# A change to a kernel

A Trainium2 kernel in Tile for eight cores. Each change is traced through the code before it is run; then its result is given, and at the end why.

## The inputs

From the reference program:

~~~python
D_MODEL = 1024
BATCH = 1
SEQ = 1024
DEPTH = 1
SSM_WIDTH = D_MODEL // 4
SSM_GROUP = 16
SSM_GROUPS = SSM_WIDTH // SSM_GROUP
SSM_STATE = 64
RET_HEAD_DIM = 64
RET_WIDTH = D_MODEL // 4
RET_HEADS = RET_WIDTH // RET_HEAD_DIM
RET_CHUNK = 128
ATT_HEAD_DIM = 64
ATT_WIDTH = D_MODEL // 2
ATT_HEADS = ATT_WIDTH // ATT_HEAD_DIM
DILATED_BRANCHES = ((128, 1), (512, 4), (2048, 16))
ATT_BLOCK = 128
MIX_WIDTH = SSM_WIDTH + RET_WIDTH + ATT_WIDTH
IN_WIDTH = SSM_WIDTH + 4 * RET_WIDTH + 3 * ATT_WIDTH
D_FF = 4 * D_MODEL
DEEPNORM_ALPHA = (2 * DEPTH) ** 0.25
DEEPNORM_BETA = (8 * DEPTH) ** -0.25
LN_EPS = 1e-5
DT_MIN = 1e-3
DT_MAX = 1e-1
kernel_name = "hymba_s5_retnet_longnet_deepnorm"
_first_inputs = setup_float32
_narrow_inputs = setup_float32
~~~

The reference program's inputs, by name, type and shape, before any split over the cores:

~~~text
x: bfloat16 [1, 1024, 1024]
w_in: bfloat16 [1, 1024, 2816]
ssm_lambda_re: bfloat16 [1, 16, 64]
ssm_lambda_im: bfloat16 [1, 16, 64]
ssm_b_re: bfloat16 [1, 16, 64, 16]
ssm_b_im: bfloat16 [1, 16, 64, 16]
ssm_c_re: bfloat16 [1, 16, 16, 64]
ssm_c_im: bfloat16 [1, 16, 16, 64]
ssm_d: bfloat16 [1, 256]
ssm_log_dt: bfloat16 [1, 16]
ssm_w_glu: bfloat16 [1, 256, 256]
ssm_b_glu: bfloat16 [1, 256]
ssm_out_norm: bfloat16 [1, 256]
ret_out_norm: bfloat16 [1, 256]
attn_out_norm: bfloat16 [1, 512]
w_out: bfloat16 [1, 1024, 1024]
ln1_w: bfloat16 [1, 1024]
ln1_b: bfloat16 [1, 1024]
mlp_w1: bfloat16 [1, 1024, 4096]
mlp_w2: bfloat16 [1, 4096, 1024]
ln2_w: bfloat16 [1, 1024]
ln2_b: bfloat16 [1, 1024]
~~~

## The kernel

This version passes the check below.

~~~python
import math
import ml_dtypes
import numpy as np
import concourse.bass as bass
from concourse import mybir
bf = mybir.dt.bfloat16
f32 = mybir.dt.float32
AF = mybir.ActivationFunctionType
OP = mybir.AluOpType
AX = mybir.AxisListType
GROUPS = [list(range(8))]
ALPHA = 2.0 ** 0.25
EPS = 1e-5
NEG = -1e30
NW2A = 8
TWO_PI = 2.0 * math.pi
MAGIC = 1.5 * 2.0 ** 23
def input_shard_spec():
    return {}
def _consts():
    i = np.arange(128)
    cols = {}
    eye = np.eye(128)
    q, k = i[:, None], i[None, :]
    prev = np.where(128 + q - k <= 128, -(128.0 + q - k), NEG)
    diag = np.where(q >= k, -(q - k).astype(float), NEG)
    par = np.where((q >= k) & (q % 2 == k % 2), -8.0 * (q - k), NEG)
    cols["eye"] = eye
    cols["att"] = np.concatenate([prev, diag, par], axis=1)
    x = np.arange(240)
    cols["w1h"] = (x[None, :] == (i // 8 + 112)[:, None]).astype(float)
    x = np.arange(192)
    cols["w2h"] = (x[None, :] == (i // 2 + 64)[:, None]).astype(float)
    x = np.arange(136)
    cols["zh"] = (x[None, :] == (8 * (i % 16) + 7)[:, None]).astype(float)
    x = np.arange(130)
    cols["zh2"] = (x[None, :] == (2 * (i % 64) + 1)[:, None]).astype(float)
    cols["m8"] = (np.arange(8)[None, :] == (i % 8)[:, None]).astype(float)
    cols["m2"] = (np.arange(2)[None, :] == (i % 2)[:, None]).astype(float)
    cols["n8"] = (np.arange(8)[None, :] == (i // 16)[:, None]).astype(float)
    cols["n2"] = (np.arange(2)[None, :] == (i // 64)[:, None]).astype(float)
    cols["blk"] = ((i[:, None] // 32) == (i[None, :] // 32)).astype(float) / 64.0
    cols["blk4"] = ((i[:, None] // 32) == np.arange(4)[None, :]).astype(float) / 64.0
    cols["ones"] = np.ones((128, 2))
    cols["rep"] = (i[:, None] == (i[None, :] % 32)).astype(float)
    cols["cmask"] = ((i[:, None] // 16) == np.arange(2)[None, :]).astype(float)
    off, o = {}, 0
    for n, a in cols.items():
        off[n] = (o, a.shape[1])
        o += a.shape[1]
    cb = np.concatenate(list(cols.values()), axis=1).astype(ml_dtypes.bfloat16)
    fc = {}
    fc["rdiff"] = np.where(k >= q, (k - q).astype(float), 1e6)
    fc["xi"] = np.broadcast_to(i[None, :] + 1.0, (128, 128))
    fc["zeta"] = (127.0 - i)[:, None]
    fc["j"] = np.broadcast_to(np.r_[np.arange(9.0), np.arange(7.0, -1.0, -1.0)][None, :], (128, 17))
    fc["mq"] = np.where(i < 64, 0.125, 0.0)[:, None]
    fc["mr"] = np.where(i < 64, 0.0, 0.125)[:, None]
    fc["c"] = np.broadcast_to(np.arange(128.0)[None, :], (128, 128))
    foff, o = {}, 0
    for n, a in fc.items():
        foff[n] = (o, a.shape[1])
        o += a.shape[1]
    cf = np.concatenate(list(fc.values()), axis=1).astype(np.float32)
    per = np.zeros((8, 4), np.float32)
    for p in range(8):
        lg = np.log(np.float32(1.0) - np.float32(2.0) ** np.float32(-5.0 - p // 2))
        per[p] = [lg, 2.0 ** -(p + 1.0), np.exp(np.float32(128.0) * lg), 4.0 * 2.0 ** -(p + 1.0)]
    return cb, off, cf, foff, per
def kernel(tc, ins, outs):
    nc = tc.nc
    V, S, P, T = nc.vector, nc.scalar, nc.gpsimd, nc.tensor
    out = outs[0]
    cb_np, cbo, cf_np, cfo, per_np = _consts()
    cb_d = nc.inline_tensor(cb_np, name="cb_tab")
    cf_d = nc.inline_tensor(cf_np, name="cf_tab")
    per_d = nc.inline_tensor(per_np, name="per_tab")
    from contextlib import ExitStack
    ET = mybir.EngineType
    with ExitStack() as es:
        cp = es.enter_context(tc.sbuf_pool(name="keep", bufs=1))
        early_cm = tc.sbuf_pool(name="early", bufs=1)
        ep_ = early_cm.__enter__()
        pp = es.enter_context(tc.psum_pool(name="ps", bufs=1))
        es.enter_context(tc.manual_schedule(engines={ET.PE, ET.DVE, ET.Activation}))
        def keep(shape, dt, name):
            return cp.tile(shape, dt, name=name)
        def early(shape, dt, name, tag=None, bufs=1):
            return ep_.tile(shape, dt, tag=tag or name, bufs=bufs, name=name)
        def psum(shape, dt=f32, tag="B"):
            return pp.tile(shape, dt, tag="ps" + tag, bufs={"A": 3, "B": 2}.get(tag, 1), name="ps")
        x = ins["x"][0]
        w_in = ins["w_in"][0].rearrange("(k p) c -> p k c", p=128)
        pid_a = nc.scalar.partition_id()
        pid_g = nc.gpsimd.partition_id()
        pid_s = nc.sync.partition_id()
        cb = keep([128, cb_np.shape[1]], bf, "cb")
        nc.sync.dma_start(out=cb[:, 0:128], in_=cb_d[:, 0:128])
        def C(n, a=0, b=None):
            o, w = cbo[n]
            return cb[:, o + a:o + (w if b is None else b)]
        xin = []
        for b in range(4):
            t = early([128, 2, 1024], bf, "xin", bufs=4)
            nc.sync.dma_start(out=t[:], in_=x[256 * b:256 * b + 256, :].rearrange("(b p) f -> p b f", p=128))
            xin += [t[:, 0, :], t[:, 1, :]]
        wz = early([128, 8, 384], bf, "wz")
        half = pid_a // 2
        lam = early([128, 2], bf, "lam")
        ldt = early([128, 1], bf, "ldt")
        cf = early([128, cf_np.shape[1]], f32, "cf")
        for g in range(2):
            nc.scalar.dma_start(out=ldt[64 * g:64 * g + 64, :], in_=ins["ssm_log_dt"][0:1, bass.ds(pid_a * 2 + g, 1)].to_broadcast([64, 1]))
        nc.scalar.dma_start(out=lam[:, 0:1], in_=ins["ssm_lambda_re"][0].rearrange("g n -> (g n)")[bass.ds(pid_a * 128, 128)].rearrange("(p o) -> p o", o=1))
        nc.scalar.dma_start(out=lam[:, 1:2], in_=ins["ssm_lambda_im"][0].rearrange("g n -> (g n)")[bass.ds(pid_a * 128, 128)].rearrange("(p o) -> p o", o=1))
        nc.scalar.dma_start(out=cf[:], in_=cf_d[:, :])
        for j in range(3):
            nc.scalar.dma_start(out=wz[:, :, 128 * j:128 * j + 64], in_=w_in[:, :, bass.ds(pid_a * 64 + 1280 + 512 * j, 64)])
            if j < 2:
                nc.scalar.dma_start(out=wz[:, :, 128 * j + 64:128 * j + 128], in_=w_in[:, :, bass.ds(half * 64 + 256 + 256 * j, 64)])
        nc.gpsimd.dma_start(out=wz[:, :, 320:352], in_=w_in[:, :, bass.ds(pid_g * 32 + 768, 32)])
        nc.gpsimd.dma_start(out=wz[:, :, 352:384], in_=w_in[:, :, bass.ds(pid_g * 32, 32)])
        per = keep([128, 4], f32, "per")
        nc.gpsimd.dma_start(out=per[:], in_=per_d[bass.ds(pid_g, 1), :].to_broadcast([128, 4]))
        braw = early([128, 2, 16], bf, "braw")
        craw = early([32, 2, 64], bf, "craw")
        dsk = early([32, 1], bf, "dsk")
        for ri, (bn, cn) in enumerate((("ssm_b_re", "ssm_c_re"), ("ssm_b_im", "ssm_c_im"))):
            nc.gpsimd.dma_start(out=braw[:, ri, :], in_=ins[bn][0, bass.ds(pid_g * 2, 2)].rearrange("g p h -> (g p) h"))
            nc.gpsimd.dma_start(out=craw[:, ri, :], in_=ins[cn][0, bass.ds(pid_g * 2, 2)].rearrange("g h p -> (g h) p"))
        nc.gpsimd.dma_start(out=dsk[:], in_=ins["ssm_d"][0, bass.ds(pid_g * 32, 32)].rearrange("(p o) -> p o", o=1))
        def F(n, a=0, b=None):
            o, w = cfo[n]
            return cf[:, o + a:o + (w if b is None else b)]
        bbd = early([128, 2, 32], bf, "bbd")
        V.memset(bbd[:], 0.0)
        cnat = early([32, 2, 2, 64], bf, "cnat")
        nc.sync.dma_start(out=cb[:, 128:], in_=cb_d[:, 128:])
        xo = keep([128, 1024], bf, "xo")
        nc.sync.dma_start(out=xo[:], in_=x[bass.ds(pid_s * 128, 128), :])
        wrg = keep([128, 8, 256], bf, "wrg")
        nc.sync.dma_start(out=wrg[:], in_=w_in[:, :, 1024:1280])
        wglu = keep([128, 2, 256], bf, "wglu")
        bglu = keep([128, 2], bf, "bglu")
        nc.sync.dma_start(out=wglu[:], in_=ins["ssm_w_glu"][0].rearrange("(q s) c -> q s c", s=2))
        nc.sync.dma_start(out=bglu[:], in_=ins["ssm_b_glu"][0].rearrange("(q s) -> q s", s=2))
        nwb = keep([128, 8], bf, "nwb")
        for nm_, a, n in (("attn_out_norm", 0, 4), ("ret_out_norm", 4, 2), ("ssm_out_norm", 6, 2)):
            nc.sync.dma_start(out=nwb[:, a:a + n], in_=ins[nm_][0].rearrange("(q s) -> q s", s=n))
        ln1 = keep([128, 2, 8], bf, "ln1")
        nc.sync.dma_start(out=ln1[:, 0, :], in_=ins["ln1_w"][0].rearrange("(k p) -> p k", p=128))
        nc.sync.dma_start(out=ln1[:, 1, :], in_=ins["ln1_b"][0].rearrange("(k p) -> p k", p=128))
        bulk = []
        def big(dst, src):
            d_ = nc.sync.dma_start(out=dst, in_=src)
            if len(bulk) >= 2:
                tc.add_manual_dep(d_.ins, bulk[-2].ins.name, mybir.DependencyInfo(mybir.DependencyClass.Sync, mybir.DependencyReason.DATA),
                                  reason="two bulk loads in flight")
            bulk.append(d_)
        wo = cp.tile([128, 8, 1024], bf, tag="wo", name="wo")
        w_out = ins["w_out"][0]
        big(wo[:, 4:6, :], w_out[256:512, :].rearrange("(q s) c -> q s c", s=2))
        big(wo[:, 6:8, :], w_out[0:256, :].rearrange("(q s) c -> q s c", s=2))
        big(wo[:, 0:4, :], w_out[512:1024, :].rearrange("(q s) c -> q s c", s=4))
        w1 = keep([128, 8, 4096], bf, "w1")
        w1d = ins["mlp_w1"][0].rearrange("(k p) c -> p k c", p=128)
        for j in range(8):
            big(w1[:, :, 512 * j:512 * j + 512], w1d[:, :, 512 * j:512 * j + 512])
        w2a = keep([128, NW2A, 1024], bf, "w2a")
        w2d = ins["mlp_w2"][0].rearrange("(f p) c -> p f c", p=128)
        for j in range(NW2A // 4):
            big(w2a[:, 4 * j:4 * j + 4, :], w2d[:, 4 * j:4 * j + 4, :])
        send = keep([128, 8, 128], bf, "send")
        sflat = send[:].rearrange("p r t -> p (r t)")
        xT = early([128, 8, 1024], bf, "xT")
        z = [early([128, 1024], bf, "z%d" % c) for c in range(3)]
        zr = early([128, 1024], bf, "zr")
        def do_x(b, on_act):
            tp = psum([128, 8, 128], bf)
            for k in range(8):
                T.transpose(tp[:, k, :], xin[b][:, 128 * k:128 * k + 128], C("eye"))
            (S.copy if on_act else V.tensor_copy)(xT[:, :, 128 * b:128 * b + 128], tp[:])
        def do_z(hb, c, on_act):
            zp = psum([128, 512], tag="po%d" % (1 + c % 2) if hb else "A")
            for k in range(8):
                T.matmul(zp[:], lhsT=wz[:, k, 128 * c:128 * c + 128], rhs=xT[:, k, 512 * hb:512 * hb + 512],
                         start=k == 0, stop=k == 7)
            dst = z[c][:, 512 * hb:512 * hb + 512]
            if c == 0:
                V.tensor_scalar(dst, zp[:], F("mq"), None, OP.mult)
                S.activation(zr[:, 512 * hb:512 * hb + 512], zp[:], AF.Identity, scale=F("mr"))
            elif on_act:
                S.copy(dst, zp[:])
            else:
                V.tensor_copy(dst, zp[:])
        lamf = early([128, 2], f32, "lamf")
        dt = early([128, 1], f32, "dt")
        lt = early([128, 2], f32, "lt")
        th = early([128, 1], f32, "th")
        ang = early([128, 2, 17], f32, "ang")
        trg = early([128, 2, 17], f32, "trg")
        phi = early([128, 1], f32, "phi")
        cang = early([128, 2, 128], f32, "cang")
        rot = early([128, 3, 128], f32, "rot")
        mag = early([128, 17], f32, "mag")
        dmat = early([128, 128], bf, "dmat")
        xi = early([128, 128], bf, "xi")
        zeta = early([128, 1], f32, "zeta")
        abias = early([128, 640], bf, "abias")
        apw = early([128, 2, 17], f32, "apw")
        rho = early([128, 2, 128], f32, "rho")
        fr = early([128, 8], f32, "fr")
        bb = early([128, 2, 32], f32, "bb")
        t32 = early([128, 2, 32], f32, "t32")
        bbb = early([128, 2, 32], bf, "bbb")
        cc = early([128, 2, 32], f32, "cc")
        G = early([128, 2, 12, 32], bf, "G")
        gt = early([128, 4, 9, 32], f32, "gt")
        et = early([128, 2, 8, 32], bf, "et")
        E = early([128, 4, 128], bf, "E")
        tm = early([128, 256], bf, "tm")
        dskf = early([128, 1], f32, "dskf")
        def reduce_angle(dst, src, shape, n):
            k_ = early(shape, f32, "ang" + n)
            V.tensor_scalar(k_[:], src, 1.0 / TWO_PI, MAGIC, OP.mult, OP.add)
            V.tensor_scalar(k_[:], k_[:], MAGIC, None, OP.subtract)
            c1 = 6.28125
            c2 = float(np.float32(TWO_PI - c1))
            V.scalar_tensor_tensor(dst, k_[:], -c1, src, OP.mult, OP.add)
            V.scalar_tensor_tensor(dst, k_[:], -c2, dst, OP.mult, OP.add)
            V.tensor_scalar(dst, dst, 3.141592, -3.141592, OP.min, OP.max)
        def tables_dt():
            S.activation(dt[:], ldt[:], AF.Exp)
            V.tensor_copy(lamf[:], lam[:])
            V.tensor_scalar(lt[:], lamf[:], dt[:], None, OP.mult)
            S.activation(mag[:], F("j"), AF.Exp, scale=lt[:, 0:1])
        def tables_ret():
            S.activation(dmat[:], F("rdiff"), AF.Exp, scale=per[:, 0:1])
            S.activation(xi[:], F("xi"), AF.Exp, scale=per[:, 0:1])
            S.activation(zeta[:], F("zeta"), AF.Exp, scale=per[:, 0:1])
        def tables_angle():
            reduce_angle(th[:], lt[:, 1:2], [128, 1], "a")
            V.tensor_scalar(ang[:, 1, :], F("j"), th[:], None, OP.mult)
            V.tensor_scalar(ang[:, 0, :], F("j"), th[:], math.pi / 2, OP.mult, OP.add)
            reduce_angle(trg[:], ang[:], [128, 2, 17], "b")
            V.tensor_copy(phi[:], trg[:, 1, 8:9])
            V.tensor_scalar(cang[:, 0, :], F("c"), phi[:], math.pi / 2, OP.mult, OP.add)
            V.tensor_scalar(cang[:, 1, :], F("c"), phi[:], None, OP.mult)
            reduce_angle(cang[:], cang[:], [128, 2, 128], "c")
            S.activation(trg[:], trg[:], AF.Sin)
            S.activation(rot[:, 0:2, :], cang[:], AF.Sin)
        def att_tables():
            V.tensor_scalar(abias[:, 0:256], C("att", 0, 256), per[:, 1:2], None, OP.mult)
            V.tensor_scalar(abias[:, 256:512], C("att", 0, 256), per[:, 3:4], None, OP.mult)
            V.tensor_scalar(abias[:, 512:640], C("att", 256, 384), per[:, 1:2], None, OP.mult)
        def tables_small():
            P.tensor_scalar(rot[:, 2, :], rot[:, 1, :], -1.0, None, OP.mult)
            V.tensor_tensor(apw[:], trg[:], mag[:].unsqueeze(1).to_broadcast([128, 2, 17]), OP.mult)
            P.memset(rho[:], 0.0)
            P.tensor_scalar(rho[:], rho[:], mag[:, 8:9], None, OP.add)
            P.memset(rho[:, 1, 0:1], 0.0)
            V.tensor_scalar(fr[:, 0:1], apw[:, 0, 1:2], -1.0, None, OP.add)
            V.tensor_tensor(fr[:, 1:2], lamf[:, 0:1], lamf[:, 0:1], OP.mult)
            V.scalar_tensor_tensor(fr[:, 1:2], lamf[:, 1:2], lamf[:, 1:2], fr[:, 1:2], OP.mult, OP.add)
            V.reciprocal(fr[:, 2:3], fr[:, 1:2])
            V.tensor_tensor(fr[:, 3:4], apw[:, 1, 1:2], lamf[:, 1:2], OP.mult)
            V.scalar_tensor_tensor(fr[:, 3:4], fr[:, 0:1], lamf[:, 0:1], fr[:, 3:4], OP.mult, OP.add)
            V.tensor_tensor(fr[:, 4:5], fr[:, 3:4], fr[:, 2:3], OP.mult)
            V.tensor_tensor(fr[:, 5:6], fr[:, 0:1], lamf[:, 1:2], OP.mult)
            V.scalar_tensor_tensor(fr[:, 5:6], apw[:, 1, 1:2], lamf[:, 0:1], fr[:, 5:6], OP.mult, OP.subtract)
            V.tensor_tensor(fr[:, 6:7], fr[:, 5:6], fr[:, 2:3], OP.mult)
            for g in range(2):
                V.tensor_copy(bbd[64 * g:64 * g + 64, :, 16 * g:16 * g + 16], braw[64 * g:64 * g + 64])
            V.tensor_scalar(t32[:, 0, :], bbd[:, 1, :], fr[:, 6:7], None, OP.mult)
            V.tensor_scalar(t32[:, 1, :], bbd[:, 0, :], fr[:, 6:7], None, OP.mult)
            V.scalar_tensor_tensor(bb[:, 0, :], bbd[:, 0, :], fr[:, 4:5], t32[:, 0, :], OP.mult, OP.subtract)
            V.scalar_tensor_tensor(bb[:, 1, :], bbd[:, 1, :], fr[:, 4:5], t32[:, 1, :], OP.mult, OP.add)
            V.tensor_copy(bbb[:], bb[:])
        def tables_c():
            V.tensor_tensor(cnat[:], craw[:].unsqueeze(2).to_broadcast([32, 2, 2, 64]),
                            C("cmask")[0:32].unsqueeze(1).unsqueeze(3).to_broadcast([32, 2, 2, 64]), OP.mult)
            cps = psum([128, 2, 32], bf)
            for ri in range(2):
                T.transpose(cps[:, ri, :], cnat[:, ri].rearrange("p g n -> p (g n)"), C("eye", 0, 32)[0:32, :])
            V.tensor_copy(cc[:], cps[:])
            dps = psum([128, 2])
            T.matmul(dps[:, 0:1], lhsT=C("rep")[0:32], rhs=dsk[:], start=True, stop=True)
            V.tensor_copy(dskf[:], dps[:, 0:1])
        def tables_big():
            def bj(a, n):
                return a.unsqueeze(2).to_broadcast([128, n, 32])
            def bc(a, n):
                return a.unsqueeze(1).to_broadcast([128, n, 32])
            gt2 = early([128, 4, 8, 32], f32, "gt2", tag="xin", bufs=4)
            P.memset(G[:, :, 0:3, :], 0.0)
            ar, ai = apw[:, 0, 9:17], apw[:, 1, 9:17]
            P.tensor_tensor(gt2[:, 0], bj(ar, 8), bc(bb[:, 0, :], 8), OP.mult)
            P.tensor_tensor(gt2[:, 1], bj(ai, 8), bc(bb[:, 1, :], 8), OP.mult)
            P.tensor_tensor(gt2[:, 2], bj(ar, 8), bc(bb[:, 1, :], 8), OP.mult)
            P.tensor_tensor(gt2[:, 3], bj(ai, 8), bc(bb[:, 0, :], 8), OP.mult)
            P.tensor_tensor(et[:, 0], gt2[:, 0], gt2[:, 1], OP.subtract)
            P.tensor_tensor(et[:, 1], gt2[:, 2], gt2[:, 3], OP.add)
            ar, ai = apw[:, 0, 0:9], apw[:, 1, 0:9]
            V.tensor_tensor(gt[:, 0], bj(ar, 9), bc(cc[:, 0, :], 9), OP.mult)
            V.tensor_tensor(gt[:, 1], bj(ai, 9), bc(cc[:, 1, :], 9), OP.mult)
            V.tensor_tensor(gt[:, 2], bj(ar, 9), bc(cc[:, 1, :], 9), OP.mult)
            V.tensor_tensor(gt[:, 3], bj(ai, 9), bc(cc[:, 0, :], 9), OP.mult)
            V.tensor_tensor(G[:, 0, 3:12, :], gt[:, 0], gt[:, 1], OP.subtract)
            V.scalar_tensor_tensor(G[:, 1, 3:12, :], gt[:, 2], -1.0, gt[:, 3], OP.mult, OP.subtract)
        def tables_pe():
            tps = psum([128, 256])
            for tau in range(4):
                for ri in range(2):
                    T.matmul(tps[32 * tau:32 * tau + 32, :], lhsT=bbb[:, ri, :],
                             rhs=G[:, ri, 3 - tau:11 - tau, :].rearrange("p j c -> p (j c)"),
                             start=ri == 0, stop=ri == 1, tile_position=(0, 32 * tau))
            V.tensor_copy(tm[:], tps[:])
            eps_ps = psum([128, 4, 128], bf)
            for ri in range(2):
                for h in range(2):
                    T.transpose(eps_ps[:, 2 * ri + h, :], et[:, ri, 4 * h:4 * h + 4, :].rearrange("p t c -> p (t c)"), C("eye"))
            V.tensor_copy(E[:], eps_ps[:])
        v1 = early([128, 8, 96], bf, "v1")
        v2 = early([128, 8, 64], bf, "v2")
        v3 = early([128, 8, 64], bf, "v3")
        kz = early([128, 8, 128], bf, "kz")
        zc = z[2]
        def do_v1(h):
            vp = psum([128, 4, 128], bf)
            for i_ in range(4):
                n = 4 * h + i_
                T.transpose(vp[:, i_, :], zc[:, 128 * n:128 * n + 128], C("eye"))
            V.tensor_copy(v1[:, 4 * h:4 * h + 4], vp[:, :, 0:96])
        def do_v2(h):
            zc2 = zc[:].rearrange("p (n i r) -> p n r i", n=2, r=4)
            vp = psum([128, 4, 128], bf)
            for r in range(4):
                T.transpose(vp[:, r, :], zc2[:, h, r, :], C("eye"))
            S.copy(v2[:, 4 * h:4 * h + 4], vp[:, :, 0:64])
        def do_v3():
            zc3 = zc[:].rearrange("p (i r) -> p r i", r=8)
            vp = psum([128, 8, 128], bf)
            for r in range(8):
                T.transpose(vp[:, r, :], zc3[:, r, :], C("eye"))
            S.copy(v3[:], vp[:, :, 0:64])
        u = early([128, 2, 128], bf, "u")
        r1 = early([128, 2, 128], f32, "r1")
        r2 = early([128, 2, 128], f32, "r2")
        ws = early([128, 2, 128], f32, "ws")
        sp = early([128, 2, 128], bf, "sp")
        y = early([128, 256], f32, "y")
        y2 = early([128, 256], f32, "y2")
        ge = early([128, 256], bf, "ge")
        def tab(i0):
            return rot[:, i0, :].unsqueeze(1).to_broadcast([128, 2, 128])
        def ssm_u():
            up = psum([128, 2, 128])
            zu = zc[96:128, :].rearrange("p (c h t) -> p h t c", h=2, t=4)
            for tau in range(4):
                for h in range(2):
                    T.matmul(up[32 * tau:32 * tau + 32, h, :], lhsT=C("eye", 96, 128)[96:128, :], rhs=zu[:, h, tau, :],
                             start=True, stop=True, tile_position=(96, 32 * tau))
            V.tensor_copy(u[:], up[:])
        def ssm_e():
            ep = psum([128, 2, 128])
            for ri in range(2):
                for h in range(2):
                    T.matmul(ep[:, ri, :], lhsT=E[:, 2 * ri + h, :], rhs=u[:, h, :], start=h == 0, stop=h == 1)
            V.tensor_tensor(r1[:], ep[:], tab(0), OP.mult)
            V.tensor_tensor(r2[:, 0, :], ep[:, 1, :], rot[:, 1, :], OP.mult)
            V.tensor_tensor(r2[:, 1, :], ep[:, 0, :], rot[:, 2, :], OP.mult)
            P.tensor_tensor(r1[:], r1[:], r2[:], OP.add)
        def ssm_scan():
            V.tensor_tensor_scan(ws[:].rearrange("p a b -> p (a b)"), rho[:].rearrange("p a b -> p (a b)"),
                                 r1[:].rearrange("p a b -> p (a b)"), 0.0, OP.mult, OP.add)
            P.tensor_tensor(r1[:], ws[:], tab(0), OP.mult)
            P.tensor_tensor(r2[:, 0, :], ws[:, 1, :], rot[:, 2, :], OP.mult)
            P.tensor_tensor(r2[:, 1, :], ws[:, 0, :], rot[:, 1, :], OP.mult)
            P.memset(sp[:, :, 0:1], 0.0)
            P.tensor_tensor(sp[:, :, 1:128], r1[:, :, 0:127], r2[:, :, 0:127], OP.add)
        def ssm_y():
            yp = psum([128, 2, 128])
            for h in range(2):
                T.matmul(yp[:, h, :], lhsT=tm[:, 128 * h:128 * h + 128], rhs=u[:, 0, :], start=True, stop=False)
                if h == 1:
                    T.matmul(yp[:, h, :], lhsT=tm[:, 0:128], rhs=u[:, 1, :], start=False, stop=False)
                for ri in range(2):
                    T.matmul(yp[:, h, :], lhsT=G[:, ri, 4 + 4 * h:8 + 4 * h, :].rearrange("p j c -> p (j c)"), rhs=sp[:, ri, :],
                             start=False, stop=ri == 1)
            V.scalar_tensor_tensor(y[:], u[:].rearrange("p a b -> p (a b)"), dskf[:], yp[:].rearrange("p a b -> p (a b)"), OP.mult, OP.add)
            P.tensor_tensor(y2[:], y[:], y[:], OP.mult)
            P.tensor_scalar(y2[:], y2[:], 0.044715, 1.0, OP.mult, OP.add)
            P.tensor_tensor(y2[:], y2[:], y[:], OP.mult)
        def ssm_out():
            S.activation(y2[:], y2[:], AF.Tanh, scale=0.7978845608028654)
            sv = sflat[96:128, :].rearrange("p (c h t) -> p h t c", h=2, t=4)
            V.scalar_tensor_tensor(ge[:], y2[:], 1.0, y[:], OP.add, OP.mult)
            for tau in range(4):
                src = ge[32 * tau:32 * tau + 32, :].rearrange("p (h c) -> p h c", h=2)
                if tau % 2:
                    S.activation(sv[:, :, tau, :], src, AF.Copy, scale=0.5)
                else:
                    V.tensor_scalar(sv[:, :, tau, :], src, 0.5, None, OP.mult)
        pass
        rqx = early([128, 8, 128], bf, "rqx", tag="wz")
        sds = []
        rsb = early([128, 8, 96], bf, "rsb")
        gtab = early([128, 32, 7], f32, "gtab")
        def ret_tables():
            P.memset(rsb[:], 0.0)
            P.memset(gtab[:], 0.0)
            P.tensor_scalar(gtab[:], gtab[:], per[:, 2:3], None, OP.add)
            P.memset(gtab[:, :, 0:1], 0.0)
        def ret_kz():
            vp = psum([128, 8, 128], bf)
            for n in range(8):
                T.transpose(vp[:, n, :], z[1][:, 128 * n:128 * n + 128], C("eye"))
            V.tensor_scalar(kz[:], vp[:], zeta[:], None, OP.mult)
            P.tensor_tensor(rqx[:], zr[:].rearrange("p (n q) -> p n q", n=8),
                            xi[:].unsqueeze(1).to_broadcast([128, 8, 128]), OP.mult)
        def ret_kv():
            kvp = psum([128, 32, 7])
            for n in range(7):
                T.matmul(kvp[:, :, n], lhsT=kz[:, n, :], rhs=v1[:, n, 64:96], start=True, stop=True)
            rst = early([128, 32, 7], f32, "rst")
            V.tensor_tensor_scan(rst[64:128].rearrange("p a b -> p (a b)"), gtab[64:128].rearrange("p a b -> p (a b)"),
                                 kvp[64:128].rearrange("p a b -> p (a b)"), 0.0, OP.mult, OP.add)
            P.tensor_copy(rsb[64:128, 1:8, 64:96], rst[64:128].rearrange("p e n -> p n e"))
        def ret_s(hb):
            if not sds:
                sds.append(early([128, 8, 128], bf, "sd", tag="xin", bufs=4))
            sd = sds[0]
            sp_ = psum([128, 4, 128])
            for n in range(4 * hb, 4 * hb + 4):
                T.matmul(sp_[:, n - 4 * hb, :], lhsT=z[1][:, 128 * n:128 * n + 128], rhs=zr[:, 128 * n:128 * n + 128],
                         start=True, stop=True)
            V.tensor_tensor(sd[:, 4 * hb:4 * hb + 4, :], sp_[:], dmat[:].unsqueeze(1).to_broadcast([128, 4, 128]), OP.mult)
        def ret_o(hb):
            op_ = psum([128, 4, 128])
            for n in range(4 * hb, 4 * hb + 4):
                T.matmul(op_[0:96, n - 4 * hb, :], lhsT=v1[:, n, :], rhs=sds[0][:, n, :], start=True, stop=n == 0)
                if n:
                    T.matmul(op_[0:96, n - 4 * hb, :], lhsT=rsb[:, n, :], rhs=rqx[:, n, :], start=False, stop=True)
            S.copy(sflat[64:96, 512 * hb:512 * hb + 512], op_[64:96].rearrange("p n q -> p (n q)"))
        q, k = z[0][:], z[1][:]
        q2 = q.rearrange("p (n i r) -> p n r i", n=2, r=4)
        k2 = k.rearrange("p (i r) -> p r i", r=4)
        q3 = q.rearrange("p (i r) -> p r i", r=8)
        k3 = k.rearrange("p (i r) -> p r i", r=8)
        blocks = {}
        for n in range(8):
            lo = 128 * max(n - 1, 0)
            blocks[n] = (q[:, 128 * n:128 * n + 128], k[:, lo:128 * n + 128], (0, 256) if n else (128, 256),
                         [v1[:, m, 0:64] for m in ((n - 1, n) if n else (n,))])
        for n in range(2):
            for r in range(4):
                blocks[8 + 4 * n + r] = (q2[:, n, r, :], k2[:, r, 0:128 * (n + 1)], (256, 512) if n else (384, 512),
                                         [v2[:, 4 * m + r, :] for m in ((0, 1) if n else (0,))])
        for c in range(8):
            blocks[16 + c] = (q3[:, c, :], k3[:, c, :], (512, 640), [v3[:, c, :]])
        gl = [[0], [1, 2], [3], [8, 9, 10, 11], [16, 17, 18, 19], [20, 21, 22, 23], [12, 13], [14, 15], [4, 5], [6, 7]]
        mb = early([128, 24], bf, "mb")
        nm = early([128, 24], f32, "nm")
        lsum = early([128, 24], f32, "lsum")
        po = [psum([128, 8, 64], tag="po0")]
        X1 = early([128, 2, 8, 8], bf, "X1")
        X2 = early([128, 2, 2, 2, 4], bf, "X2")
        hm = early([128, 3, 8], f32, "hm")
        hM = early([128, 8], f32, "hM")
        he = early([128, 3, 8], f32, "he")
        hl = early([128, 3, 8], f32, "hl")
        hw = early([128, 3, 8], f32, "hw")
        hb2 = early([128, 8], bf, "hb2")
        P.memset(hw[:], 0.0)
        Y1 = early([128, 8, 8], bf, "Y1")
        osc = early([128, 3, 8, 64], bf, "osc")
        P.memset(osc[:, 2], 0.0)
        def hub(si, src, h):
            V.tensor_tensor(X1[:, si, 4 * h:4 * h + 4], src[:, 4 * h:4 * h + 4].unsqueeze(2).to_broadcast([128, 4, 8]),
                            C("m8").unsqueeze(1).to_broadcast([128, 4, 8]), OP.mult)
            V.tensor_tensor(X2[:, si, h], src[:, 8 + 4 * h:12 + 4 * h].unsqueeze(1).to_broadcast([128, 2, 4]),
                            C("m2").unsqueeze(2).to_broadcast([128, 2, 4]), OP.mult)
            hp = psum([128, 2, 8])
            for i_ in range(4):
                n = 4 * h + i_
                T.matmul(hp[:, 0], lhsT=C("w1h", 112 - 16 * n, 240 - 16 * n), rhs=X1[:, si, n], start=i_ == 0, stop=False)
            T.matmul(hp[:, 1], lhsT=C("w2h", 64 - 64 * h, 192 - 64 * h), rhs=X2[:, si, h].rearrange("p b r -> p (b r)"),
                     start=False, stop=True)
            return hp
        def merge_max(h):
            r = slice(64 * h, 64 * h + 64)
            hp = hub(0, mb, h)
            V.tensor_copy(hm[r, 0:2], hp[r])
            V.tensor_copy(hm[r, 2], mb[r, 16:24])
            V.tensor_tensor(hM[r], hm[r, 0], hm[r, 1], OP.max)
            V.tensor_tensor(hM[r], hM[r], hm[r, 2], OP.max)
            V.tensor_tensor(he[r], hm[r], hM[r].unsqueeze(1).to_broadcast([64, 3, 8]), OP.subtract)
            S.activation(he[r], he[r], AF.Exp)
        wbs = {}
        def merge_a(h):
            r = slice(64 * h, 64 * h + 64)
            V.tensor_tensor(hl[r, 2], lsum[r, 16:24], he[r, 2], OP.mult)
            hp = hub(1, lsum, h)
            V.tensor_tensor(hl[r, 0:2], hp[r], he[r, 0:2], OP.mult)
            V.tensor_tensor(hl[r, 0], hl[r, 0], hl[r, 1], OP.add)
            V.tensor_tensor(hl[r, 0], hl[r, 0], hl[r, 2], OP.add)
            V.reciprocal(hl[r, 1], hl[r, 0])
            V.tensor_tensor(hw[r], he[r], hl[r, 1].unsqueeze(1).to_broadcast([64, 3, 8]), OP.mult)
            V.tensor_tensor(Y1[:, :, 4 * h:4 * h + 4], hw[:, 0].unsqueeze(2).to_broadcast([128, 8, 4]),
                            C("n8", 4 * h, 4 * h + 4).unsqueeze(1).to_broadcast([128, 8, 4]), OP.mult)
            V.tensor_tensor(hb2[:], hw[:, 1], C("n2", h, h + 1).to_broadcast([128, 8]), OP.mult)
            bp = psum([128, 2, 4])
            for c in range(8):
                T.matmul(bp[:, 0], lhsT=C("zh", 7 - c, 135 - c), rhs=Y1[:, c, 4 * h:4 * h + 4], start=c == 0, stop=False)
            for b in range(2):
                T.matmul(bp[:, 1], lhsT=C("zh2", 1 - b, 129 - b), rhs=hb2[:, 4 * b:4 * b + 4], start=False, stop=b == 1)
            wb = early([128, 2, 4], f32, "wb%d" % h)
            V.tensor_copy(wb[:], bp[:])
            wbs[h] = wb
        def merge_b(h):
            r = slice(64 * h, 64 * h + 64)
            wb = wbs[h]
            hs = slice(4 * h, 4 * h + 4)
            V.tensor_tensor(osc[r, 2], po[2][r], hw[r, 2].unsqueeze(2).to_broadcast([64, 8, 64]), OP.mult)
            for br in range(2):
                V.tensor_tensor(osc[:, br, hs], po[br][:, hs], wb[:, br].unsqueeze(2).to_broadcast([128, 4, 64]), OP.mult)
            mp = psum([128, 512], tag="A")
            m3 = mp[0:64, :].rearrange("p (i r) -> p r i", r=8)
            for c in range(8):
                T.matmul(m3[:, c, :], lhsT=osc[:, 2, c, :], rhs=C("eye", 64 * h, 64 * h + 64), start=c == 0, stop=False)
            for i_ in range(4):
                T.matmul(mp[0:64, 128 * i_:128 * i_ + 128], lhsT=osc[:, 0, 4 * h + i_, :], rhs=C("eye"), start=False, stop=False)
            m2 = mp[0:64, :].rearrange("p (i r) -> p r i", r=4)
            for i_ in range(4):
                T.matmul(m2[:, i_, :], lhsT=osc[:, 1, 4 * h + i_, :], rhs=C("eye"), start=False, stop=i_ == 3)
            S.copy(sflat[0:64, 512 * h:512 * h + 512], mp[0:64, :])
        def scores(gi):
            g = gl[gi]
            w = blocks[g[0]][2][1] - blocks[g[0]][2][0]
            nb = len(g)
            sps = psum([128, nb, w], tag="A")
            for i_, b in enumerate(g):
                qa, ka, (b0, b1), vs = blocks[b]
                T.matmul(sps[:, i_, :], lhsT=qa, rhs=ka, start=True, stop=False)
                T.matmul(sps[:, i_, :], lhsT=C("eye"), rhs=abias[:, b0:b1], start=False, stop=True)
            cs = slice(g[0], g[0] + nb)
            V.tensor_reduce(mb[:, cs], sps[:], AX.X, OP.max)
            V.tensor_scalar(nm[:, cs], mb[:, cs], -1.0, None, OP.mult)
            pr = early([128, nb, w], bf, "pr", bufs=3)
            for i_, b in enumerate(g):
                S.activation(pr[:, i_, :], sps[:, i_, :], AF.Exp, bias=nm[:, b:b + 1], accum_out=lsum[:, b:b + 1])
            return pr, nb * w // 128
        def ptrans(st_):
            pr, ns = st_
            ptp = psum([128, ns, 128], bf, tag="A")
            prf = pr[:].rearrange("p a (b c) -> p (a b) c", c=128)
            for s_ in range(ns):
                T.transpose(ptp[:, s_, :], prf[:, s_, :], C("eye"))
            pt = early([128, ns, 128], bf, "pt", bufs=3)
            V.tensor_copy(pt[:], ptp[:])
            return pt
        def pvmm(gi, pt):
            s_ = 0
            for b in gl[gi]:
                vs = blocks[b][3]
                for vi, va in enumerate(vs):
                    T.matmul(po[b // 8][:, b % 8, :], lhsT=pt[:, s_, :], rhs=va, start=vi == 0, stop=vi == len(vs) - 1)
                    s_ += 1
        xoT = keep([128, 8, 128], bf, "xoT")
        gate = keep([128, 2, 128], f32, "gate")
        nwf = keep([128, 8], f32, "nwf")
        mh = keep([128, 4], f32, "mh")
        bgf = keep([128, 2], f32, "bgf")
        wrgv = wrg[:].rearrange("p k (q s) -> p k s q", s=2)
        def do_gate():
            tp = psum([128, 8, 128], bf)
            for k_ in range(8):
                T.transpose(tp[:, k_, :], xo[:, 128 * k_:128 * k_ + 128], C("eye"))
            S.copy(xoT[:], tp[:])
            gp = psum([128, 2, 128])
            for s in range(2):
                for k_ in range(8):
                    T.matmul(gp[:, s, :], lhsT=wrgv[:, k_, s], rhs=xoT[:, k_, :], start=k_ == 0, stop=k_ == 7)
            S.activation(gate[:], gp[:], AF.Tanh, scale=0.5)
            V.scalar_tensor_tensor(gate[:], gate[:], 1.0, gp[:], OP.add, OP.mult)
        def own_consts():
            P.tensor_copy(nwf[:, 0:4], nwb[:, 0:4])
            P.tensor_scalar(nwf[:, 4:8], nwb[:, 4:8], 0.5, None, OP.mult)
            P.memset(mh[:], -0.5)
            P.tensor_scalar(bgf[:], bglu[:], 0.5, None, OP.mult)
        SC, PT = {}, {}
        def sc(g):
            SC[g] = scores(g)
        def tr(g):
            PT[g] = ptrans(SC[g])
        def pv(g):
            pvmm(g, PT[g])
        rb = keep([128, 4, 128], bf, "rb")
        ab = keep([128, 4, 128], bf, "ab")
        do_x(0, 0)
        do_x(1, 0)
        tables_dt()
        do_x(2, 0)
        do_x(3, 1)
        tables_angle()
        do_z(0, 0, 1)
        do_z(0, 1, 1)
        do_x(4, 0)
        do_z(0, 2, 1)
        do_x(5, 0)
        do_x(6, 1)
        do_x(7, 0)
        tables_ret()
        att_tables()
        do_v1(0)
        do_v2(0)
        sc(0)
        sc(1)
        own_consts()
        ret_tables()
        do_z(1, 0, 0)
        tr(0)
        sc(2)
        pv(0)
        tables_small()
        do_z(1, 1, 1)
        tr(1)
        sc(3)
        pv(1)
        tables_c()
        do_z(1, 2, 0)
        po.extend(psum([128, 8, 64], tag="po%d" % i_) for i_ in (1, 2))
        tr(2)
        do_v3()
        sc(4)
        pv(2)
        tr(3)
        sc(5)
        pv(3)
        tables_big()
        ssm_u()
        do_v1(1)
        do_v2(1)
        ret_kz()
        do_gate()
        tr(4)
        sc(6)
        pv(4)
        tables_pe()
        ret_s(0)
        tr(5)
        sc(7)
        pv(5)
        ssm_e()
        ret_kv()
        merge_max(0)
        tr(6)
        sc(8)
        pv(6)
        ssm_scan()
        ret_s(1)
        ret_o(0)
        tr(7)
        sc(9)
        pv(7)
        merge_a(0)
        ssm_y()
        ret_o(1)
        merge_b(0)
        tr(8)
        merge_max(1)
        pv(8)
        ssm_out()
        with tc.collective(replica_groups=GROUPS, shared_outs=[rb[:], ab[:]], sems=2) as ccol:
            ra, rc = ccol.sems
            inc = 0
            for a in range(2):
                inc += ccol.remote_dma_broadcast_einops(rb[:, 2 * a:2 * a + 2], send[64 + 32 * a:96 + 32 * a], remote_sem=ra,
                                                        rearrange="R (p s) S f -> S (R p) s f", sizes={"p": 16})
            ccol.wait_inc(ra, inc, acquire=[rb[:]])
            tr(9)
            pv(9)
            merge_a(1)
            merge_b(1)
            inc = ccol.remote_dma_broadcast_einops(ab[:], send[0:64], remote_sem=rc, rearrange="R (p s) S f -> S (R p) s f", sizes={"p": 16})
            gate_dma = ccol.last_trigger
            ccol.wait_inc(rc, inc, acquire=[ab[:]])
        early_cm.__exit__(None, None, None)
        lp = es.enter_context(tc.sbuf_pool(name="late", bufs=1, reuse_waits="tile"))
        def late(shape, dt, name):
            return lp.tile(shape, dt, name=name)
        lnb = late([128, 4, 1024], bf, "lnb")
        w2b = late([128, 32 - NW2A, 1024], bf, "w2b")
        def behind_exchange(d_):
            tc.add_manual_dep(d_.ins, gate_dma.ins.name, mybir.DependencyInfo(mybir.DependencyClass.Sync, mybir.DependencyReason.DATA),
                              reason="weights behind the exchange")
        for j in range(NW2A // 4, 8):
            behind_exchange(nc.sync.dma_start(out=w2b[:, 4 * j - NW2A:4 * j + 4 - NW2A, :], in_=w2d[:, 4 * j:4 * j + 4, :]))
            if j == NW2A // 4:
                for q_, nm_ in enumerate(("ln1_w", "ln1_b", "ln2_w", "ln2_b")):
                    behind_exchange(nc.sync.dma_start(out=lnb[:, q_, :], in_=ins[nm_][0:1, :].to_broadcast([128, 1024])))
        ym = keep([128, 4, 128], bf, "ym")
        mp = psum([128, 128])
        for s in range(2):
            T.matmul(mp[:], lhsT=C("blk"), rhs=rb[:, s, :], start=s == 0, stop=s == 1)
        d = late([128, 2, 128], f32, "d")
        V.tensor_tensor(d[:], rb[:, 0:2, :], mp[:].unsqueeze(1).to_broadcast([128, 2, 128]), OP.subtract)
        dq = late([128, 2, 128], bf, "dq")
        S.activation(dq[:], d[:], AF.Square)
        vp2 = psum([128, 4])
        for s in range(2):
            T.matmul(vp2[:], lhsT=dq[:, s, :], rhs=C("blk4"), start=s == 0, stop=s == 1)
        rs = keep([128, 4], f32, "rs")
        V.tensor_scalar(rs[:], vp2[:], EPS, None, OP.add)
        P.tensor_tensor(rs[:], rs[:], mh[:], OP.pow)
        rsx = keep([128, 4, 32], bf, "rsx")
        V.tensor_copy(rsx[:], rs[:].unsqueeze(2).to_broadcast([128, 4, 32]))
        rsp = psum([128, 128])
        T.matmul(rsp[:], lhsT=rsx[:].rearrange("p a b -> p (a b)"), rhs=C("eye"), start=True, stop=True)
        V.tensor_tensor(d[:], d[:], rsp[:].unsqueeze(1).to_broadcast([128, 2, 128]), OP.mult)
        for s in range(2):
            V.scalar_tensor_tensor(ym[:, s, :], d[:, s, :], nwf[:, 4 + s:5 + s], gate[:, s, :], OP.mult, OP.mult)
        wglv = wglu[:].rearrange("p k (q s) -> p k s q", s=2)
        sg = psum([128, 2, 128])
        for so in range(2):
            for s in range(2):
                T.matmul(sg[:, so, :], lhsT=wglv[:, s, so], rhs=rb[:, 2 + s, :], start=s == 0, stop=s == 1)
        se = late([128, 2, 128], f32, "se")
        for s in range(2):
            S.activation(se[:, s, :], sg[:, s, :], AF.Tanh, bias=bgf[:, s:s + 1], scale=0.5)
        V.scalar_tensor_tensor(se[:], se[:], 1.0, rb[:, 2:4, :], OP.add, OP.mult)
        sqs = late([128, 2, 128], bf, "sqs")
        S.activation(sqs[:], se[:], AF.Square)
        for s in range(2):
            V.tensor_scalar(ym[:, 2 + s, :], se[:, s, :], nwf[:, 6 + s:7 + s], None, OP.mult)
        rp = psum([128, 2])
        for s in range(2):
            T.matmul(rp[:, 0:1], lhsT=sqs[:, s, :], rhs=C("ones", 0, 1), start=s == 0, stop=s == 1)
        rn = keep([128, 2], f32, "rn")
        def rms(dst, src, scale):
            V.tensor_scalar(dst, src, scale, EPS, OP.mult, OP.add)
            P.tensor_tensor(dst, dst, mh[:, 0:1], OP.pow)
        rms(rn[:, 0:1], rp[:, 0:1], 1.0 / 1024)
        acc = late([128, 1024], f32, "acc")
        for hf in range(2):
            cs = slice(512 * hf, 512 * hf + 512)
            hps = psum([128, 512], tag="A")
            for s in range(2):
                T.matmul(hps[:], lhsT=ym[:, s, :], rhs=wo[:, 4 + s, cs], start=s == 0, stop=s == 1)
            V.scalar_tensor_tensor(acc[:, cs], xo[:, cs], ALPHA, hps[:], OP.mult, OP.add)
        for hf in range(2):
            cs = slice(512 * hf, 512 * hf + 512)
            hps = psum([128, 512], tag="A")
            for s in range(2):
                T.matmul(hps[:], lhsT=ym[:, 2 + s, :], rhs=wo[:, 6 + s, cs], start=s == 0, stop=s == 1)
            V.scalar_tensor_tensor(acc[:, cs], hps[:], rn[:, 0:1], acc[:, cs], OP.mult, OP.add)
        abw = late([128, 4, 128], bf, "abw")
        for s in range(4):
            V.tensor_scalar(abw[:, s, :], ab[:, s, :], nwf[:, s:s + 1], None, OP.mult)
        asq = late([128, 4, 128], bf, "asq")
        S.activation(asq[:], ab[:], AF.Square)
        rp = psum([128, 2])
        for s in range(4):
            T.matmul(rp[:, 0:1], lhsT=asq[:, s, :], rhs=C("ones", 0, 1), start=s == 0, stop=s == 3)
        rms(rn[:, 1:2], rp[:, 0:1], 1.0 / 512)
        st = keep([128, 2, 6], f32, "st")
        for hf in range(2):
            cs = slice(512 * hf, 512 * hf + 512)
            hps = psum([128, 512], tag="A")
            for s in range(4):
                T.matmul(hps[:], lhsT=abw[:, s, :], rhs=wo[:, s, cs], start=s == 0, stop=s == 3)
            V.scalar_tensor_tensor(acc[:, cs], hps[:], rn[:, 1:2], acc[:, cs], OP.mult, OP.add)
            V.bn_stats(st[:, hf, :], acc[:, cs])
        mv = keep([128, 2], f32, "mv")
        V.bn_aggr(mv[:], st[:].rearrange("p a b -> p (a b)"))
        rsd = keep([128, 1], f32, "rsd")
        rms(rsd[:], mv[:, 1:2], 1.0)
        xn = late([128, 1024], bf, "xn")
        x1T = late([128, 8, 128], bf, "x1T")
        lnc = late([128, 2, 8], f32, "lnc")
        V.tensor_copy(lnc[:], ln1[:])
        nmr = late([128, 1], f32, "nmr")
        V.scalar_tensor_tensor(nmr[:], mv[:, 0:1], -1.0, rsd[:], OP.mult, OP.mult)
        V.tensor_scalar(xn[:, 0:512], acc[:, 0:512], mv[:, 0:1], rsd[:], OP.subtract, OP.mult)
        S.activation(xn[:, 512:1024], acc[:, 512:1024], AF.Identity, scale=rsd[:], bias=nmr[:])
        for hf in range(2):
            tp = psum([128, 4, 128], bf)
            for k_ in range(4):
                c_ = 128 * (4 * hf + k_)
                T.transpose(tp[:, k_, :], xn[:, c_:c_ + 128], C("eye"))
            for k_ in range(4):
                q_ = 4 * hf + k_
                if hf:
                    S.activation(x1T[:, q_, :], tp[:, k_, :], AF.Identity, scale=lnc[:, 0, q_:q_ + 1], bias=lnc[:, 1, q_:q_ + 1])
                else:
                    V.tensor_scalar(x1T[:, q_, :], tp[:, k_, :], lnc[:, 0, q_:q_ + 1], lnc[:, 1, q_:q_ + 1], OP.mult, OP.add)
        x1 = late([128, 1024], bf, "x1")
        P.tensor_tensor(x1[:], xn[:], lnb[:, 0, :], OP.mult)
        P.tensor_tensor(x1[:], x1[:], lnb[:, 1, :], OP.add)
        h1 = late([128, 32, 128], bf, "h1")
        for j in range(8):
            hps = psum([128, 4, 128], tag="A")
            for i_ in range(4):
                f = 4 * j + i_
                for k_ in range(8):
                    T.matmul(hps[:, i_, :], lhsT=w1[:, k_, 128 * f:128 * f + 128], rhs=x1T[:, k_, :], start=k_ == 0, stop=k_ == 7)
            rl = lp.tile([128, 4, 128], bf, tag="rl", bufs=2, name="rl")
            S.activation(rl[:], hps[:], AF.Relu)
            V.tensor_tensor(h1[:, 4 * j:4 * j + 4, :], rl[:], rl[:], OP.mult)
        y2s = late([128, 1024], f32, "y2s")
        st2 = late([128, 2, 6], f32, "st2")
        for hf in range(2):
            cs = slice(512 * hf, 512 * hf + 512)
            hps = psum([128, 512], tag="po%d" % hf)
            for f in range(32):
                T.matmul(hps[:], lhsT=h1[:, f, :], rhs=w2a[:, f, cs] if f < NW2A else w2b[:, f - NW2A, cs], start=f == 0, stop=f == 31)
            V.scalar_tensor_tensor(y2s[:, cs], x1[:, cs], ALPHA, hps[:], OP.mult, OP.add)
            V.bn_stats(st2[:, hf, :], y2s[:, cs])
        mv2 = late([128, 2], f32, "mv2")
        V.bn_aggr(mv2[:], st2[:].rearrange("p a b -> p (a b)"))
        rsd2 = late([128, 1], f32, "rsd2")
        rms(rsd2[:], mv2[:, 1:2], 1.0)
        on = late([128, 1024], bf, "on")
        for hf in range(2):
            cs = slice(512 * hf, 512 * hf + 512)
            V.tensor_scalar(on[:, cs], y2s[:, cs], mv2[:, 0:1], rsd2[:], OP.subtract, OP.mult)
            V.tensor_tensor(on[:, cs], on[:, cs], lnb[:, 2, cs], OP.mult)
            V.tensor_tensor(on[:, cs], on[:, cs], lnb[:, 3, cs], OP.add)
        gat = cp.tile([128, 8, 1024], bf, tag="wo", name="gat")
        with tc.collective(replica_groups=GROUPS, shared_outs=[gat[:]], sems=1) as ccol:
            (recv,) = ccol.sems
            inc = ccol.remote_dma_broadcast_einops(gat[:], on[:], remote_sem=recv, repeat="R p f -> S p R f")
            ccol.wait_inc(recv, inc, acquire=[gat[:]])
        nc.sync.dma_start(out=out[0].rearrange("(r p) f -> p r f", r=8, p=128), in_=gat[:])
~~~

## The check

Each version is built for the chip and then run in the instruction-level simulator with its race detector on. The run must end, and the outputs must be finite and agree with the reference within bounds. A version can fail by a data race, a semaphore race, a deadlock, NaN or inf, wrong values, a read of memory that it has not written, or a refusal by the build. The simulator fills memory that was never written with NaN and refuses most reads of bytes that still belong to an earlier tile. Tile gives a tile its slot at its first write; tiles of one tag take their slots in the order in which the code first writes them, while other ready work may be reordered; a deadlock over slots is found when the kernel is built. The race detector takes semaphore waits and drains, with what follows from them, as order. Queue order serves between TensorE's matmuls and transposes, except in the row-tile case below; on another engine it does not order a compute instruction's write after an earlier compute instruction's read, whatever the distance. It also counts as data races, when nothing orders them, two engines on one PSUM bank and 32-partition quadrant, reads included; two matmuls from different row tiles of one tiling mode into one bank and quadrant; and two Pool instructions in which different Q7 cores both read or both write the same 16 partitions, the cores being counted from each operand's start partition. A wait on an engine's compute instruction covers its earlier compute instructions. Most reads of SBUF or PSUM bytes last written under another tensor's name are refused, padding included.

## Change 1, to the kernel above

~~~diff
--- before.py
+++ after.py
@@ -3,6 +3,7 @@
 import numpy as np
 import concourse.bass as bass
 from concourse import mybir
+from concourse.replica_groups import get_cc_xor_peer_info
 bf = mybir.dt.bfloat16
 f32 = mybir.dt.float32
 AF = mybir.ActivationFunctionType
@@ -808,27 +809,38 @@
             S.activation(rl[:], hps[:], AF.Relu)
             V.tensor_tensor(h1[:, 4 * j:4 * j + 4, :], rl[:], rl[:], OP.mult)
         y2s = late([128, 1024], f32, "y2s")
-        st2 = late([128, 2, 6], f32, "st2")
-        for hf in range(2):
-            cs = slice(512 * hf, 512 * hf + 512)
-            hps = psum([128, 512], tag="po%d" % hf)
+        st2 = late([128, 3, 6], f32, "st2")
+        for q_, (c0, c1) in enumerate(((0, 512), (512, 768), (768, 1024))):
+            cs = slice(c0, c1)
+            hps = psum([128, c1 - c0], tag="po%d" % q_)
             for f in range(32):
                 T.matmul(hps[:], lhsT=h1[:, f, :], rhs=w2a[:, f, cs] if f < NW2A else w2b[:, f - NW2A, cs], start=f == 0, stop=f == 31)
             V.scalar_tensor_tensor(y2s[:, cs], x1[:, cs], ALPHA, hps[:], OP.mult, OP.add)
-            V.bn_stats(st2[:, hf, :], y2s[:, cs])
+            V.bn_stats(st2[:, q_, :], y2s[:, cs])
         mv2 = late([128, 2], f32, "mv2")
         V.bn_aggr(mv2[:], st2[:].rearrange("p a b -> p (a b)"))
         rsd2 = late([128, 1], f32, "rsd2")
         rms(rsd2[:], mv2[:, 1:2], 1.0)
+        nmr2 = late([128, 1], f32, "nmr2")
+        V.scalar_tensor_tensor(nmr2[:], mv2[:, 0:1], -1.0, rsd2[:], OP.mult, OP.mult)
         on = late([128, 1024], bf, "on")
-        for hf in range(2):
-            cs = slice(512 * hf, 512 * hf + 512)
-            V.tensor_scalar(on[:, cs], y2s[:, cs], mv2[:, 0:1], rsd2[:], OP.subtract, OP.mult)
+        gat = cp.tile([128, 8, 1024], bf, tag="wo", name="gat")
+        halves = [slice(512 * hf, 512 * hf + 512) for hf in range(2)]
+        S.activation(on[:, halves[0]], y2s[:, halves[0]], AF.Identity, scale=rsd2[:], bias=nmr2[:])
+        V.tensor_scalar(on[:, halves[1]], y2s[:, halves[1]], mv2[:, 0:1], rsd2[:], OP.subtract, OP.mult)
+        for cs in halves:
             V.tensor_tensor(on[:, cs], on[:, cs], lnb[:, 2, cs], OP.mult)
             V.tensor_tensor(on[:, cs], on[:, cs], lnb[:, 3, cs], OP.add)
-        gat = cp.tile([128, 8, 1024], bf, tag="wo", name="gat")
-        with tc.collective(replica_groups=GROUPS, shared_outs=[gat[:]], sems=1) as ccol:
-            (recv,) = ccol.sems
-            inc = ccol.remote_dma_broadcast_einops(gat[:], on[:], remote_sem=recv, repeat="R p f -> S p R f")
-            ccol.wait_inc(recv, inc, acquire=[gat[:]])
-        nc.sync.dma_start(out=out[0].rearrange("(r p) f -> p r f", r=8, p=128), in_=gat[:])
+        with tc.collective(replica_groups=GROUPS, shared_outs=[gat[:]], sems=2) as ccol:
+            for arm in tc.SwitchCoreId([ET.Pool]):
+                rank = arm.logical % 8
+                to = get_cc_xor_peer_info(arm.logical, rank, node_id_4=arm.node_id_4)
+                for hf, cs in enumerate(halves):
+                    ccol.remote_dma(gat[:, rank, cs], on[:, cs], remote_sem=ccol.sems[hf], pid=to.peer_pid, routing_id=to.peer_routing_id,
+                                    dma_engine_mask=to.peer_dma_mask)
+                if rank == 0:
+                    n_inc = sum(bin(get_cc_xor_peer_info(arm.logical ^ r, r, node_id_4=arm.node_id_4).peer_dma_mask).count("1") for r in range(8))
+                    for hf, cs in enumerate(halves):
+                        ccol.wait_inc(ccol.sems[hf], n_inc, acquire=[gat[:, :, cs]])
+        for cs in halves:
+            nc.sync.dma_start(out=out[0].rearrange("(r p) f -> p r f", r=8, p=128)[:, :, cs], in_=gat[:, :, cs])
~~~

### Trace

1. The hunks in order.
 - An import of `get_cc_xor_peer_info`.
 - `st2` grows from [128, 2, 6] to [128, 3, 6] in the late pool. The second MLP product is cut at 0, 512, 768 and 1024, with PSUM tags po0, po1, po2.
 - A new `nmr2` [128, 1] f32 is computed on Vector.
 - The normalisation is split: columns 0..511 on Scalar, 512..1023 on Vector. The two affine operations per half stay on Vector.
 - `gat` (tag "wo") is named earlier.
 - The broadcast collective with one semaphore becomes `remote_dma` calls inside `tc.SwitchCoreId([ET.Pool])`, with two semaphores. The wait sits under `if rank == 0`.
 - The output DMA is split into two column halves.

2. PSUM for the three-way product.
 - Trip q_=0 uses [128, 512] f32, 2048 bytes, one bank of po0. Trip 1 uses [128, 256], 1024 bytes, po1. Trip 2 is the same size on po2.
 - Banks in the pool: A 3, B 2, po0, po1, po2 one each, 8 in all. No new tag appears, since `po.extend(... for i_ in (1, 2))` already made po1 and po2.
 - Could po2 still be held? Its last tile is `po[2]`, read by `merge_b(1)` long before. That releases it, and a matmul first write takes the slot.
 - Could Vector read po0 while TensorE writes the same bank? The write of trip 1 goes to po1, another bank. No conflict there.

3. Matmul shapes and accumulation.
 - f=0 has `start=True`, f=31 has `stop=True`. In trip 1 the rhs is `w2a[:, f, 512:768]` for f=0..7 and `w2b[:, f - 8, 512:768]` for f=8..31; in trip 2, 768:1024. The last index of w2b is 23 of 24.
 - One open group per bank, so no `first_mm` clears another group's bits. The columns 0..1023 are covered exactly once.

4. Statistics.
 - `bn_stats` writes `st2[:, q_, :]` for q_=0, 1, 2 over 512, 256 and 256 columns. `bn_aggr` reads all 18 values, and all are written.
 - Does aggregation weigh 512 against 256 correctly? The Trainium skill does not say what the six numbers are. Six per chunk leaves room for a count with each mean and spread, two triples, in which case unequal chunks are weighted. The printed lines do not decide this. It remains a small doubt.

5. Space.
 - `st2` goes from 48 to 72 bytes per partition and `nmr2` adds 4 before padding. Tens of bytes. `gat` has the same shape as before and shares the slot of `wo`. Growth is negligible.

6. The normalisation.
 - `nmr2` = -mean * rsd2, from `mv2` (Vector) and `rsd2` (last written by Pool in `rms`). Tile sees the dependency and puts the wait.
 - Scalar computes `rsd2*y + nmr2`, equal to (y - mean)*rsd. The [128, 1] scale and bias are legal SBUF pointer operands.
 - Vector writes `on[:, 512:1024]`, a disjoint range. The later `V.tensor_tensor(on[:, 0:512], ...)` reads and rewrites what Scalar wrote, and Tile orders that pair. In manual order, Vector does its half first and then waits for Scalar, which waits only for `nmr2`. No cycle.
 - The values match the old formula up to rounding.

7. Who receives what in the new exchange? The line is `to = get_cc_xor_peer_info(arm.logical, rank, node_id_4=arm.node_id_4)` with `rank = arm.logical % 8`. By its name and the later use `arm.logical ^ r, r`, the second argument is the xor mask.
 - Arm logical 0: rank 0, peer 0 ^ 0 = 0. Core 0 writes its own `gat[:, 0, cs]`.
 - Arm logical 1: rank 1, peer 1 ^ 1 = 0. Core 1 writes `gat[:, 1, cs]` on core 0.
 - Arm logical 5: rank 5, peer 5 ^ 5 = 0. Slot 5 on core 0.
 - Arm logical 7: peer 7 ^ 7 = 0. Slot 7 on core 0.
 There is no loop over r around the sends; the only loop is over `halves`. So each core sends two DMAs, all to core 0. It is a gather to one core, where the removed line was a broadcast with `repeat="R p f -> S p R f"`.

8. Semaphore counts on core 0.
 - `n_inc` sums, for r=0..7, the set bits of the mask that sender `arm.logical ^ r` uses with xor r. With logical 0 those senders are 0..7 and each uses rank r, so the same mask is counted. One semaphore per half: eight senders each on `ccol.sems[0]` and `ccol.sems[1]`.
 - Could half 1's increments satisfy half 0's wait? They are separate semaphores, so no. The full count is needed for each, so partial landings do not satisfy the wait.
 - Does each engine in the mask add exactly one? The skill's account, that each participating engine's last descriptor posts a +1, agrees with counting bits. The builder's exact convention for `remote_dma` is not printed.

9. Readiness of the destination.
 - Could a peer write into core 0's `gat` while `wo` there is still being read? `wo` is last read by the output projection, ahead of the MLP. `shared_outs=[gat[:]]` declares the destination to the collective, as the former broadcast did. How the ready signals are made is not printed.

10. What do cores 1..7 read afterwards?
 - The output statement stands outside any arm: `nc.sync.dma_start(out=out[0]...[:, :, cs], in_=gat[:, :, cs])`. It runs on all eight cores, twice.
 - On core 3: who wrote `gat` there? Step 7 leaves no sender with peer 3, and core 3's own data goes to core 0. There is no local copy into `gat`. The wait and its `acquire=[gat[:, :, cs]]` exist only under `rank == 0`, so core 3 acquires nothing.
 - `gat` holds 8 × 1024 × 2 = 16384 bytes per partition in the slot with tag "wo". Those bytes were last written by `big(wo[:, 4:6, :], ...)`, `big(wo[:, 6:8, :], ...)` and `big(wo[:, 0:4, :], ...)`, under the name `wo`.
 - So the DMA on cores 1..7 reads all 16384 bytes per partition as another tile's data. The check refuses such a read. Were it allowed, those cores' output would be the bytes of `w_out`, finite and wrong.

11. Can anything excuse this? `shared_outs` might mark the tile as written on every core, or only core 0's run might be examined. Neither is shown in the printed lines. Core 0 itself is complete: slots 0..7, both halves, waited and acquired before the output DMAs.

12. Output DMA on core 0. Rearranged [p, r, f] with `[:, :, cs]` of [128, 8, 512] on both sides; the two halves cover all columns. Tile should hold the sync DMA behind the acquire in the Pool arm.

13. Weighing. PSUM, statistics, normalisation and counts on core 0 mostly close. The fault that stands on every schedule is step 10: seven cores store `gat` that nobody wrote for them, from a slot that still holds `wo`. The refused read comes before any comparison of values, so a stale-data read is forecast ahead of wrong values. The remaining chance of passing rests on only core 0 being examined.

Verdict before the run: it reads memory that it has not written, or goes out of bounds (chance of passing: 30 in 100).

### Result

The version read memory that it had not written, or went out of bounds.

~~~text
concourse.bass_interp.WorkerFailure: Worker process crashed during simulation: 2 (exit code 1), 3 (exit code 1), 7 (exit code 1)
Worker 2 raised RuntimeError: Attempt to read data for sbuf tensor gat_1548 (id: 162) accessed memory that's potentially conflicting with
- wo_166 (line 161, id: 27)
(The other workers' errors are in this exception's `raised`, and on stderr.)
~~~

## Trying a fix

Step 10, resting on step 7, found this: the message's workers 2, 3 and 7 read `gat_1548` over `wo_166` because no send names them as peer. A repair can fill every core's `gat`. Looping over all eight xor masks keeps the halved, peer-to-peer exchange and leaves every core's output complete.

~~~diff
--- before.py
+++ after.py
@@ -835,12 +835,12 @@
             for arm in tc.SwitchCoreId([ET.Pool]):
                 rank = arm.logical % 8
-                to = get_cc_xor_peer_info(arm.logical, rank, node_id_4=arm.node_id_4)
                 for hf, cs in enumerate(halves):
-                    ccol.remote_dma(gat[:, rank, cs], on[:, cs], remote_sem=ccol.sems[hf], pid=to.peer_pid, routing_id=to.peer_routing_id,
-                                    dma_engine_mask=to.peer_dma_mask)
-                if rank == 0:
-                    n_inc = sum(bin(get_cc_xor_peer_info(arm.logical ^ r, r, node_id_4=arm.node_id_4).peer_dma_mask).count("1") for r in range(8))
-                    for hf, cs in enumerate(halves):
-                        ccol.wait_inc(ccol.sems[hf], n_inc, acquire=[gat[:, :, cs]])
+                    for r in range(8):
+                        to = get_cc_xor_peer_info(arm.logical, r, node_id_4=arm.node_id_4)
+                        ccol.remote_dma(gat[:, rank, cs], on[:, cs], remote_sem=ccol.sems[hf], pid=to.peer_pid, routing_id=to.peer_routing_id,
+                                        dma_engine_mask=to.peer_dma_mask)
+                n_inc = sum(bin(get_cc_xor_peer_info(arm.logical ^ r, r, node_id_4=arm.node_id_4).peer_dma_mask).count("1") for r in range(8))
+                for hf, cs in enumerate(halves):
+                    ccol.wait_inc(ccol.sems[hf], n_inc, acquire=[gat[:, :, cs]])
         for cs in halves:
             nc.sync.dma_start(out=out[0].rearrange("(r p) f -> p r f", r=8, p=128)[:, :, cs], in_=gat[:, :, cs])
~~~

Each core now sends each half to the eight peers its masks reach, so slots 0 to 7 are filled everywhere, and each arm announces the count its own eight senders add. Both halves are acquired before the stores. The new risks are sixteen sends per arm, which the collective may limit, and masks whose bits may not equal the increments on cores other than 0. Both look smaller than the fault removed. Chance of passing: 72 in 100.

The patched version passed the check.

The run confirms that with every core's slots filled the exchange and both stores pass, though the patched version was not run on a chip. The patch cures the fault and gives up the change's one-receiver gather. Confining the stores to core 0 was another place, untried. The cause's "workers 2, 3 and 7 read `gat_1548` over `wo_166`" goes too far: the printed message shows that read for worker 2 only, and a crash for 3 and 7.

## Why change 1 failed

The deciding rule comes from the stated check: most reads of SBUF or PSUM bytes last written under another tensor's name are refused, and the message shows that this one is. Before the change the broadcast with `repeat="R p f -> S p R f"` wrote `gat` on every core, so each core's output DMA read its own filled tile. `wait_inc` declares a count and writes nothing; on cores 1 to 7 the join pads the arms up to core 0's count, so there the output DMA passes the wait with no data landed.

The refusal is the simulator's; without it seven cores would store stale weights, while core 0 is complete (not run on a chip).

The trace in hindsight. The forecast was right, and for the real cause. Steps 7 and 10 decided it.

Step 6's "waits only for `nmr2`" leaves out that the Scalar activation also reads `y2s`, written by Vector, and `rsd2`, last written by Pool. Vector computes `nmr2` after writing `y2s` and from `rsd2`, so a wait for it covers both and the step's conclusion holds. Step 10's "core 3 acquires nothing" is loose: a read of `gat` after the join is held for the largest count over the arms, but on core 3 the join pads that count and no data stands behind it.

The failing run settles step 11's first doubt: `shared_outs` does not mark `gat` as written on a core that receives nothing. The message refutes its second as worded, and with it the hope in step 13: workers other than core 0 were examined, and their crashes failed the version. Whether those cores' output values are compared stays open, since the patched version fills `gat` on all eight. Its pass also speaks, within the check's bounds, against step 4's doubt about unequal `bn_stats` chunks, and for step 8's counting of mask bits. Steps 8 and 9 still rest on builder conventions not printed.

To carry over. When a broadcast becomes a gather to one core, check on each other core who writes the receive tile before a statement outside the arms reads it, above all when that tile reuses another tile's slot.
